# Sparse-attention layer: K and Q projections, top-k rounds and attention items put in a hand-written engine order, with output-projection weights loaded early

A Trainium2 kernel in Tile, reviewed for correctness before it was run.

## The reference

~~~python
import math
import jax, jax.numpy as jnp
from jax import lax
import numpy as np
D_MODEL = 1024
BATCH = 1
SEQ = 512
DEPTH = 2
N_MIXERS = 2
N_A = (DEPTH + 1) // 2
N_B = DEPTH // 2
MLA_HEADS = 16
MLA_Q_RANK = 512
MLA_KV_RANK = 256
MLA_NOPE = 64
MLA_ROPE = 32
MLA_V = 64
MLA_IN = MLA_Q_RANK + MLA_KV_RANK + MLA_ROPE
DSA_HEADS = 16
DSA_KV_HEADS = 4
DSA_GROUP = DSA_HEADS // DSA_KV_HEADS
DSA_HEAD_DIM = 64
IDX_HEADS = 8
IDX_DIM = 64
TOPK_MAX = 256
DSA_IN = (DSA_HEADS * DSA_HEAD_DIM + 2 * DSA_KV_HEADS * DSA_HEAD_DIM
          + IDX_HEADS * IDX_DIM + IDX_DIM + IDX_HEADS)
MEM_LEN = 256
XA_HEADS = 4
XA_HEAD_DIM = D_MODEL // XA_HEADS
FFN_HIDDEN = -(-8 * D_MODEL // (3 * 256)) * 256
REL_BUCKETS = 32
REL_MAX_DIST = 128
Q_BLOCK = 128
ROPE_BASE = 10000.0
LN_EPS = 1e-5
RMS_EPS = 1e-6
ALPHA = (2 * DEPTH) ** 0.25
BETA = (8 * DEPTH) ** -0.25
kernel_name = "hybrid_mla_dsa_deepnorm_block"
def layer_norm(x, g, b):
    x32 = x.astype(jnp.float32)
    mu = jnp.mean(x32, axis=-1, keepdims=True)
    var = jnp.mean(jnp.square(x32 - mu), axis=-1, keepdims=True)
    y = (x32 - mu) * lax.rsqrt(var + LN_EPS) * g.astype(jnp.float32) + b.astype(jnp.float32)
    return y.astype(x.dtype)
def rms_norm(x, g):
    x32 = x.astype(jnp.float32)
    y = x32 * lax.rsqrt(jnp.mean(jnp.square(x32), axis=-1, keepdims=True) + RMS_EPS)
    return (y * g.astype(jnp.float32)).astype(x.dtype)
def apply_rope(x, pos):
    r = x.shape[-1]
    inv_freq = ROPE_BASE ** (-jnp.arange(0, r, 2, dtype=jnp.float32) / r)
    ang = pos.astype(jnp.float32)[..., None] * inv_freq
    cos = jnp.cos(ang)[:, :, None, :]
    sin = jnp.sin(ang)[:, :, None, :]
    x32 = x.astype(jnp.float32)
    x1, x2 = x32[..., : r // 2], x32[..., r // 2:]
    out = jnp.concatenate([x1 * cos - x2 * sin, x1 * sin + x2 * cos], axis=-1)
    return out.astype(x.dtype)
def t5_bucket(dist):
    max_exact = REL_BUCKETS // 2
    n = jnp.maximum(dist, 0)
    nf = jnp.maximum(n, 1).astype(jnp.float32)
    large = max_exact + (jnp.log(nf / max_exact) / math.log(REL_MAX_DIST / max_exact)
                         * (REL_BUCKETS - max_exact)).astype(jnp.int32)
    large = jnp.minimum(large, REL_BUCKETS - 1)
    return jnp.where(n < max_exact, n, large)
def to_blocks(a, nb):
    return jnp.moveaxis(a.reshape(a.shape[0], nb, Q_BLOCK, *a.shape[2:]), 1, 0)
def from_blocks(a):
    a = jnp.moveaxis(a, 0, 1)
    return a.reshape(a.shape[0], a.shape[1] * a.shape[2], *a.shape[3:])
gather_rows = jax.vmap(lambda table, idx: table[idx])
def dense_causal_attention(q, k, v, scale):
    s_len = q.shape[1]
    nb = s_len // Q_BLOCK
    key_idx = jnp.arange(s_len)
    def one_block(args):
        q_blk, start = args
        logits = jnp.einsum('bqhd,bkhd->bhqk', q_blk, k).astype(jnp.float32) * scale
        q_idx = start + jnp.arange(Q_BLOCK)
        causal = key_idx[None, :] <= q_idx[:, None]
        logits = jnp.where(causal[None, None], logits, -jnp.inf)
        p = jax.nn.softmax(logits, axis=-1).astype(v.dtype)
        return jnp.einsum('bhqk,bkhd->bqhd', p, v)
    out = lax.map(one_block, (to_blocks(q, nb), jnp.arange(nb) * Q_BLOCK))
    return from_blocks(out)
def mla_mixer(x, pos, w_in, q_norm, w_uq, kv_norm, w_ukv, w_o):
    b, s, _ = x.shape
    h = x @ w_in
    c_q = h[..., :MLA_Q_RANK]
    c_kv = h[..., MLA_Q_RANK:MLA_Q_RANK + MLA_KV_RANK]
    k_rope = h[..., MLA_Q_RANK + MLA_KV_RANK:]
    q = (rms_norm(c_q, q_norm) @ w_uq).reshape(b, s, MLA_HEADS, MLA_NOPE + MLA_ROPE)
    q = jnp.concatenate([q[..., :MLA_NOPE], apply_rope(q[..., MLA_NOPE:], pos)], axis=-1)
    kv = (rms_norm(c_kv, kv_norm) @ w_ukv).reshape(b, s, MLA_HEADS, MLA_NOPE + MLA_V)
    k_nope, v = kv[..., :MLA_NOPE], kv[..., MLA_NOPE:]
    k_rope = apply_rope(k_rope[:, :, None, :], pos)
    k = jnp.concatenate([k_nope, jnp.broadcast_to(k_rope, (b, s, MLA_HEADS, MLA_ROPE))], axis=-1)
    out = dense_causal_attention(q, k, v, (MLA_NOPE + MLA_ROPE) ** -0.5)
    return out.reshape(b, s, MLA_HEADS * MLA_V) @ w_o
def dsa_mixer(x, pos, rel_bias, w_in, w_o):
    b, s, _ = x.shape
    nb = s // Q_BLOCK
    topk = min(TOPK_MAX, s // 4)
    h = x @ w_in
    o1 = DSA_HEADS * DSA_HEAD_DIM
    o2 = o1 + DSA_KV_HEADS * DSA_HEAD_DIM
    o3 = o2 + DSA_KV_HEADS * DSA_HEAD_DIM
    o4 = o3 + IDX_HEADS * IDX_DIM
    o5 = o4 + IDX_DIM
    q = h[..., :o1].reshape(b, s, DSA_HEADS, DSA_HEAD_DIM)
    k = h[..., o1:o2].reshape(b, s, DSA_KV_HEADS, DSA_HEAD_DIM)
    v = h[..., o2:o3].reshape(b, s, DSA_KV_HEADS, DSA_HEAD_DIM)
    q_idx = h[..., o3:o4].reshape(b, s, IDX_HEADS, IDX_DIM)
    k_idx = h[..., o4:o5]
    w_idx = h[..., o5:] * (IDX_HEADS ** -0.5)
    key_idx = jnp.arange(s)
    def one_block(args):
        q_blk, qi_blk, wi_blk, pos_blk, start = args
        t_idx = start + jnp.arange(Q_BLOCK)
        causal = key_idx[None, :] <= t_idx[:, None]
        dots = jnp.einsum('bqhd,bkd->bqhk', qi_blk, k_idx).astype(jnp.float32) * (IDX_DIM ** -0.5)
        score = jnp.einsum('bqh,bqhk->bqk', wi_blk.astype(jnp.float32), jax.nn.relu(dots))
        score = jnp.where(causal[None], score, -jnp.inf)
        _, sel = lax.top_k(score, topk)
        sel_ok = sel <= t_idx[None, :, None]
        k_sel = gather_rows(k, sel)
        v_sel = gather_rows(v, sel)
        pos_sel = gather_rows(pos, sel)
        qg = q_blk.reshape(b, Q_BLOCK, DSA_KV_HEADS, DSA_GROUP, DSA_HEAD_DIM)
        logits = jnp.einsum('bqngd,bqknd->bqngk', qg, k_sel).astype(jnp.float32) * (DSA_HEAD_DIM ** -0.5)
        bucket = t5_bucket(pos_blk[:, :, None] - pos_sel)
        bias = rel_bias[bucket].astype(jnp.float32)
        bias = bias.reshape(b, Q_BLOCK, topk, DSA_KV_HEADS, DSA_GROUP).transpose(0, 1, 3, 4, 2)
        logits = jnp.where(sel_ok[:, :, None, None, :], logits + bias, -jnp.inf)
        p = jax.nn.softmax(logits, axis=-1).astype(v.dtype)
        o = jnp.einsum('bqngk,bqknd->bqngd', p, v_sel)
        return o.reshape(b, Q_BLOCK, DSA_HEADS * DSA_HEAD_DIM)
    out = lax.map(one_block, (to_blocks(q, nb), to_blocks(q_idx, nb), to_blocks(w_idx, nb),
                              to_blocks(pos, nb), jnp.arange(nb) * Q_BLOCK))
    return from_blocks(out) @ w_o
def memory_cross_attention(x, mem, w_q, w_kv, w_o):
    b, s, _ = x.shape
    m = mem.shape[1]
    q = (x @ w_q).reshape(b, s, XA_HEADS, XA_HEAD_DIM)
    kv = (mem @ w_kv).reshape(b, m, 2, XA_HEADS, XA_HEAD_DIM)
    k, v = kv[:, :, 0], kv[:, :, 1]
    logits = jnp.einsum('bshd,bmhd->bhsm', q, k).astype(jnp.float32) * (XA_HEAD_DIM ** -0.5)
    p = jax.nn.softmax(logits, axis=-1).astype(v.dtype)
    o = jnp.einsum('bhsm,bmhd->bshd', p, v)
    return o.reshape(b, s, D_MODEL) @ w_o
def swiglu_ffn(x, w_in, w_down):
    h = x @ w_in
    g, u = h[..., :FFN_HIDDEN], h[..., FFN_HIDDEN:]
    return (jax.nn.silu(g) * u) @ w_down
def setup_inputs(seed: int = 0) -> dict:
    key = jax.random.key(seed)
    ks = jax.random.split(key, 24)
    f32 = jnp.float32
    def w(k, shape, fan_in, scale=1.0):
        return jax.random.normal(k, shape, f32) * (fan_in ** -0.5) * scale
    x = jax.random.normal(ks[0], (BATCH, SEQ, D_MODEL), f32)
    mem = jax.random.normal(ks[1], (BATCH, MEM_LEN, D_MODEL), f32)
    offset = jax.random.randint(ks[2], (BATCH, 1), 0, 1024, dtype=jnp.int32)
    positions = (offset + jnp.arange(SEQ, dtype=jnp.int32)[None, :]).astype(jnp.int32)
    rel_bias = jax.random.normal(ks[3], (REL_BUCKETS, DSA_HEADS), f32) * 0.5
    return {
        "x": x,
        "mem": mem,
        "positions": positions,
        "rel_bias": rel_bias,
        "mla_w_in": w(ks[4], (N_A, D_MODEL, MLA_IN), D_MODEL),
        "mla_q_norm": 1.0 + 0.01 * jax.random.normal(ks[5], (N_A, MLA_Q_RANK), f32),
        "mla_w_uq": w(ks[6], (N_A, MLA_Q_RANK, MLA_HEADS * (MLA_NOPE + MLA_ROPE)), MLA_Q_RANK),
        "mla_kv_norm": 1.0 + 0.01 * jax.random.normal(ks[7], (N_A, MLA_KV_RANK), f32),
        "mla_w_ukv": w(ks[8], (N_A, MLA_KV_RANK, MLA_HEADS * (MLA_NOPE + MLA_V)), MLA_KV_RANK),
        "mla_w_o": w(ks[9], (N_A, MLA_HEADS * MLA_V, D_MODEL), MLA_HEADS * MLA_V, BETA),
        "dsa_w_in": w(ks[10], (N_B, D_MODEL, DSA_IN), D_MODEL),
        "dsa_w_o": w(ks[11], (N_B, DSA_HEADS * DSA_HEAD_DIM, D_MODEL), DSA_HEADS * DSA_HEAD_DIM, BETA),
        "xa_w_q": w(ks[12], (DEPTH, D_MODEL, D_MODEL), D_MODEL),
        "xa_w_kv": w(ks[13], (DEPTH, D_MODEL, 2 * D_MODEL), D_MODEL),
        "xa_w_o": w(ks[14], (DEPTH, D_MODEL, D_MODEL), D_MODEL, BETA),
        "ffn_w_in": w(ks[15], (DEPTH, D_MODEL, 2 * FFN_HIDDEN), D_MODEL),
        "ffn_w_down": w(ks[16], (DEPTH, FFN_HIDDEN, D_MODEL), FFN_HIDDEN, BETA),
        "ln_g": 1.0 + 0.01 * jax.random.normal(ks[17], (DEPTH, 3, D_MODEL), f32),
        "ln_b": 0.01 * jax.random.normal(ks[18], (DEPTH, 3, D_MODEL), f32),
    }
def reference(x, mem, positions, rel_bias, mla_w_in, mla_q_norm, mla_w_uq, mla_kv_norm,
              mla_w_ukv, mla_w_o, dsa_w_in, dsa_w_o, xa_w_q, xa_w_kv, xa_w_o,
              ffn_w_in, ffn_w_down, ln_g, ln_b):
    for i in range(DEPTH):
        j = i // N_MIXERS
        if i % N_MIXERS == 0:
            y = mla_mixer(x, positions, mla_w_in[j], mla_q_norm[j], mla_w_uq[j],
                          mla_kv_norm[j], mla_w_ukv[j], mla_w_o[j])
        else:
            y = dsa_mixer(x, positions, rel_bias, dsa_w_in[j], dsa_w_o[j])
        x = layer_norm(ALPHA * x + y, ln_g[i, 0], ln_b[i, 0])
        y = memory_cross_attention(x, mem, xa_w_q[i], xa_w_kv[i], xa_w_o[i])
        x = layer_norm(ALPHA * x + y, ln_g[i, 1], ln_b[i, 1])
        y = swiglu_ffn(x, ffn_w_in[i], ffn_w_down[i])
        x = layer_norm(ALPHA * x + y, ln_g[i, 2], ln_b[i, 2])
    return x
_drawn_inputs = setup_inputs
def setup_inputs(seed=0):
    import zlib
    import numpy as np
    out = dict(_drawn_inputs(seed))
    spreads = {}
    factors = {'mla_q_norm': 8.0, 'mla_kv_norm': 8.0}
    for name, (base, spread) in spreads.items():
        noise = np.random.default_rng([zlib.crc32(name.encode()), seed]).standard_normal(out[name].shape)
        drawn = base * np.exp(spread * noise) if base else spread * noise
        out[name] = __import__('jax').numpy.asarray(drawn.astype(out[name].dtype))
    for name, factor in factors.items():
        out[name] = (out[name] * factor).astype(out[name].dtype)
    return out
~~~

## The kernel before

This version passed the check below.

Parts that the change does not touch are left out, as marked.

~~~python
import math
from contextlib import ExitStack
import numpy as np
import concourse.bass as bass
import concourse.tile as tile
from concourse import mybir
from concourse.masks import make_identity
from concourse._compat import with_exitstack
F32 = mybir.dt.float32
FR = mybir.dt.float32r
I32 = mybir.dt.int32
AF = mybir.ActivationFunctionType
ALU = mybir.AluOpType
AX = mybir.AxisListType
PSUM = bass.MemoryType.PSUM
DRAM = bass.MemoryType.DRAM
P = 128
S = 512
D = 1024
NT = S // P
NK = D // P
MEM = 256
FFN = 2816
NJ = FFN // P
FFN_GROUPS = ((0, 4), (4, 8), (8, 12), (12, 16), (16, 22))
NG = len(FFN_GROUPS) - 1
FS = FFN_GROUPS[NG][0] * P
ALPHA = 4.0 ** 0.25
LN_EPS = 1e-5
RMS_EPS = 1e-6
BIG = 2.0 ** 100
TOPK = 128
GW = 640
WARM = 8
INV_FREQ = [1.0, 0.5623413324356079, 0.3162277638912201, 0.17782793939113617,
# ... lines 36 to 38 left out
BUCKET_LO = [0, 1, 2, 3, 4, 5, 6, 7, 8, 9, 10, 11, 12, 13, 14, 15, 16, 19, 21, 24, 27, 31, 35, 40,
# ... lines 40 to 57 left out
def tile_hybrid_mla_dsa_deepnorm_block(ctx: ExitStack, tc: tile.TileContext, A: dict, out: bass.AP):
    nc = tc.nc
    cp = ctx.enter_context(tc.tile_pool(name="cp", bufs=1))
    wp = ctx.enter_context(tc.tile_pool(name="wp", bufs=5))
    tp = ctx.enter_context(tc.tile_pool(name="tp", bufs=2))
    pp = ctx.enter_context(tc.tile_pool(name="pp", bufs=4, space=PSUM))
    dp = ctx.enter_context(tc.tile_pool(name="dp", bufs=1, space=DRAM))
# ... lines 65 to 68 left out
    def t2(dt=F32, shape=(P, 512)):
        return tp.tile(list(shape), dt, tag="t2", name=nm("t2"), bufs=39)
    def t8(dt=FR, shape=(P, 4, 512)):
        return tp.tile(list(shape), dt, tag="t8", name=nm("t8"), bufs=9)
    def small(n=1):
        return tp.tile([P, n], F32, tag="sm", name=nm("sm"), bufs=32)
    def bank(tag, shape=(P, 512)):
        return pp.tile(list(shape), F32, tag=tag, name=nm("ps"))
    def split(h, l, src, eng=None):
        nc.scalar.copy(h, src)
        (eng or nc.vector).tensor_tensor(l, src, h.bitcast(F32), op=ALU.subtract)
# ... lines 80 to 83 left out
    def chunk(src, shape, eng=None):
        n = int(np.prod(shape[1:]))
        raw = wp.tile([P, 1024], F32, tag="raw", name=nm("raw"), bufs=3)
        nc.sync.dma_start(raw[:, :n], src)
        h = wp.tile([P, 1024], FR, tag="wh", name=nm("wh"))
        l = wp.tile([P, 1024], FR, tag="wl", name=nm("wl"))
# ... lines 90 to 93 left out
        return (h[:, :n].rearrange("p (k m) -> p k m", k=k), l[:, :n].rearrange("p (k m) -> p k m", k=k))
    def mm3(ps, st, mv, start, stop, more=False):
        nc.tensor.matmul(ps, st[0], mv[0], start=start, stop=False, skip_group_check=more)
        nc.tensor.matmul(ps, st[0], mv[1], start=False, stop=False, skip_group_check=more)
        nc.tensor.matmul(ps, st[1], mv[0], start=False, stop=stop, skip_group_check=more)
    ident = cp.tile([P, P], F32, name="ident")
    make_identity(nc, ident)
    warm = pp.tile([P, 512], F32, tag="b", name="warm")
    for _ in range(WARM):
        nc.tensor.matmul(warm[:, 0:P], ident, ident, start=True, stop=True)
    identr = cp.tile([P, P], FR, name="identr")
    nc.vector.tensor_copy(identr, ident)
    identn = cp.tile([P, P], FR, name="identn")
# ... lines 107 to 111 left out
    cst = cp.tile([P, 8], F32, name="cst")
    mhalf = cp.tile([P, 1], F32, name="mhalf")
    nc.gpsimd.memset(mhalf, -0.5)
    X = [None, None]
    def x_of(tt):
        return X[tt // 2][:, tt % 2]
    def load_x(src):
        for i in range(2):
            X[i] = t8(F32, (P, 2, D))
            nc.sync.dma_start(X[i], src[2 * P * i:2 * P * i + 2 * P, :].rearrange("(t p) d -> p t d", p=P))
    xsp = dp.tile([S, D], F32, name="xsp")
    scr = dp.tile([5, 16, P, GW], F32, name="scr")
    vscr = dp.tile([16, GW], F32, name="vscr")
    flag = cp.tile([1, 1], I32, name="flag")
    ones = cp.tile([P, 1], F32, name="ones")
    nc.gpsimd.memset(ones, 1.0)
    def hi_lo(src, rows, cols):
        res = []
        for op, arg in ((ALU.arith_shift_right, 16), (ALU.bitwise_and, 0xFFFF)):
# ... lines 131 to 137 left out
    raw_w = [wp.tile([P, 4, 256], F32, tag="raw", name=nm("raw"), bufs=3) for _ in range(2)]
# ... lines 139 to 147 left out
    NR, NC = 73, 7
    def general_bias():
# ... lines 150 to 168 left out
        g = nc.gpsimd
        r = nc.values_load(flag[0:1, 0:1], engines=(mybir.EngineType.Pool,), min_val=0, max_val=1)
        with tc.If(r != 0):
            pk_, pq_ = t2(I32), t2(I32)
# ... lines 173 to 177 left out
            kh, kl, qh, ql = t2(), t2(), t2(), t2()
            for src, n, h_, l_ in ((pk_, S, kh, kl), (pq_, NT, qh, ql)):
                g.tensor_copy(h_[:, :n], src.bitcast(mybir.dt.int16).rearrange("p (k two) -> p k two", two=2)[:, :n, 1])
                g.tensor_copy(l_[:, :n], src.bitcast(mybir.dt.uint16).rearrange("p (k two) -> p k two", two=2)[:, :n, 0])
            g.tensor_scalar(rel, rel, 8.0, None, op0=ALU.mult)
            d, e = t2(F32, (P, P)), t2(F32, (P, P))
            ge = [t2(F32, (P, P)), t2(F32, (P, P))]
# ... lines 185 to 187 left out
            for qt in range(NT):
                c0 = 127 + 384 - 128 * qt
                for kb in range(qt + 1):
                    ks = slice(P * kb, P * kb + P)
                    g.tensor_scalar(d, kh[:, ks], -1.0, qh[:, qt:qt + 1], op0=ALU.mult, op1=ALU.add)
                    g.tensor_scalar(e, kl[:, ks], -1.0, ql[:, qt:qt + 1], op0=ALU.mult, op1=ALU.add)
                    g.tensor_scalar(d, d, 65536.0, None, op0=ALU.mult)
                    g.tensor_tensor(d, d, e, op=ALU.add)
                    g.memset(ge[0], 1.0)
                    for b in range(32):
                        now, nxt = ge[b % 2], ge[(b + 1) % 2]
                        if b < 31:
                            g.tensor_scalar(nxt, d, float(BUCKET_LO[b + 1]), None, op0=ALU.is_ge)
                            g.tensor_tensor(now, now, nxt, op=ALU.subtract)
                        for c in range(4):
                            dst = acc[c] if b == 0 else tmp
                            g.tensor_tensor(dst, now.unsqueeze(1).broadcast_to((P, 4, P)),
                                            relv[:, b, 4 * c:4 * c + 4].unsqueeze(2).broadcast_to((P, 4, P)), op=ALU.mult)
                            if b:
                                g.tensor_tensor(acc[c], acc[c], tmp, op=ALU.add)
                    for c in range(4):
                        g.dma_start(scr[1 + qt, 4 * c:4 * c + 4, :, c0 + P * kb:c0 + P * kb + P].rearrange("h p k -> p h k"),
                                    acc[c])
        yield
    def bias_table():
# ... lines 213 to 219 left out
        for oh, (lo, hi) in zip(ohs, cols):
            pb = bank("a")
            nc.tensor.matmul(pb[0:16, 0:hi - lo], relb[0:32, 0:16], oh[0:32, 0:hi - lo], start=True, stop=True)
            vb = t2()
            nc.scalar.mul(vb[0:16, 0:hi - lo], pb[0:16, 0:hi - lo], 8.0)
# ... lines 225 to 230 left out
    def rstd_of(var, scale, eps):
        a = small()
        nc.gpsimd.tensor_scalar(a, var, scale, eps, op0=ALU.mult, op1=ALU.add)
        b = small()
        nc.gpsimd.tensor_tensor(b, a, mhalf, op=ALU.pow)
        return b
    def k_of(tiles, k):
        h, l = tiles[k // 4]
        return h[:, k % 4], l[:, k % 4]
    def load_ln(i, j):
        gb = t8(F32, (P, 2, D))
        nc.sync.dma_start(gb[:, 0], A["ln_g"][i, j:j + 1].broadcast_to((P, D)))
        nc.sync.dma_start(gb[:, 1], A["ln_b"][i, j:j + 1].broadcast_to((P, D)))
        return gb
    LASTS = (((0, 512), (512, 1024)), ((0, 704), (704, 1024)))
    TAIL = ((0, 256), (256, 512))
    class Norm:
        def __init__(self, gb, last=False, spill=False):
            self.gb, self.last, self.spill = gb, last, spill
            self.stats = {}
            self.XT = None if last else [(t8(), t8()) for _ in range(2)]
        def stat(self, tt, n, c0=0, c1=512):
            if tt not in self.stats:
# ... lines 254 to 258 left out
        def finish(self, tt):
# ... lines 260 to 262 left out
            if self.last:
                for (c0, c1), eng in zip(LASTS[tt == NT - 1], (nc.vector, nc.gpsimd)):
                    sl = slice(c0, c1)
                    nc.vector.scalar_tensor_tensor(x_of(tt)[:, sl], x_of(tt)[:, sl], mv[:, 0:1], self.gb[:, 0, sl],
                                                   op0=ALU.subtract, op1=ALU.mult)
                for (c0, c1), eng in zip(LASTS[tt == NT - 1], (nc.vector, nc.gpsimd)):
                    sl = slice(c0, c1)
                    if eng is nc.vector:
                        eng.scalar_tensor_tensor(x_of(tt)[:, sl], x_of(tt)[:, sl], rs, self.gb[:, 1, sl],
                                                 op0=ALU.mult, op1=ALU.add)
                    else:
                        nc.scalar.mul(x_of(tt)[:, sl], x_of(tt)[:, sl], rs)
                        eng.tensor_tensor(x_of(tt)[:, sl], x_of(tt)[:, sl], self.gb[:, 1, sl], op=ALU.add)
                    nc.sync.dma_start(out[P * tt:P * tt + P, sl], x_of(tt)[:, sl])
                return
            for n in range(2):
                sl = slice(512 * n, 512 * n + 512)
                nc.vector.scalar_tensor_tensor(x_of(tt)[:, sl], x_of(tt)[:, sl], mv[:, 0:1], self.gb[:, 0, sl],
                                               op0=ALU.subtract, op1=ALU.mult)
                nc.vector.scalar_tensor_tensor(x_of(tt)[:, sl], x_of(tt)[:, sl], rs, self.gb[:, 1, sl],
                                               op0=ALU.mult, op1=ALU.add)
                pt = bank("b", (P, 4, P))
                for k in range(4):
                    nc.tensor.transpose(pt[:, k], x_of(tt)[:, 512 * n + P * k:512 * n + P * k + P], ident)
                h, l = self.XT[n]
                split(h[:, :, P * tt:P * tt + P], l[:, :, P * tt:P * tt + P], pt)
            if self.spill:
                nc.sync.dma_start(xsp[P * tt:P * tt + P, :], x_of(tt))
    def residual(ps, tt, n, first, c0=0, c1=512):
        x = x_of(tt)[:, 512 * n + c0:512 * n + c1]
        ps = ps[:, c0:c1]
        if first:
            nc.vector.scalar_tensor_tensor(x, x, ALPHA, ps, op0=ALU.mult, op1=ALU.add)
        else:
            nc.vector.tensor_tensor(x, x, ps, op=ALU.add)
    def out_proj(src, w, kc, norm, first):
        nk = 2 * kc
        for n in range(2):
            ws = [chunk(w(n, c), (P, 2, 512)) for c in range(kc)] if n else None
            if n == 0:
                ps = [bank("b") for _ in range(NT)]
                for c in range(kc):
                    wh, wl = chunk(w(n, c), (P, 2, 512))
                    for i in range(2):
                        k = 2 * c + i
                        sh, sl = src(k)
                        for tt in range(NT):
                            ts_ = slice(P * tt, P * tt + P)
                            mm3(ps[tt], (sh[:, ts_], sl[:, ts_]), (wh[:, i], wl[:, i]), k == 0, k == nk - 1)
                for tt in range(NT):
                    residual(ps[tt], tt, n, first)
                    if norm:
                        norm.stat(tt, n)
            else:
                for tt in range(NT):
                    ts_ = slice(P * tt, P * tt + P)
                    parts = TAIL if norm.last and tt == NT - 1 else ((0, 512),)
                    for c0, c1 in parts:
                        p1 = bank("b")
                        for k in range(nk):
                            sh, sl = src(k)
                            wh, wl = ws[k // 2]
                            mm3(p1[:, c0:c1], (sh[:, ts_], sl[:, ts_]), (wh[:, k % 2, c0:c1], wl[:, k % 2, c0:c1]), k == 0, k == nk - 1)
                        if tt and c0 == 0:
                            norm.finish(tt - 1)
                        residual(p1, tt, n, first, c0, c1)
                        norm.stat(tt, n, c0, c1)
                norm.finish(NT - 1)
    HALVES = ((0, 256), (256, 512))
    def proj(ps, w, XT, cols):
        for k in range(NK):
            xh, xl = k_of(XT, k)
            mm3(ps[:, cols[0]:cols[1]], (w[0][:, k], w[1][:, k]),
                (xh[:, cols[0]:cols[1]], xl[:, cols[0]:cols[1]]), k == 0, k == NK - 1)
    def proj_tiles(ws, XT, halves):
        pss = [bank("a") for _ in ws]
        if halves:
            for cols in HALVES:
                for ps, w in zip(pss, ws):
                    proj(ps, w, XT, cols)
        else:
            for ps, w in zip(pss, ws):
                proj(ps, w, XT, (0, 512))
        return pss
    class Softmax:
        def __init__(self, parts):
            self.parts = parts
            self.nb, self.sm = small(4), small(4)
        def exp(self, i, src, scale, in1=None):
            Sx, nb = self.parts[i], self.nb[:, i:i + 1]
            if in1 is not None:
                nc.vector.tensor_tensor_reduce(out=Sx, in0=src, in1=in1, op0=ALU.add, op1=ALU.min,
                                               scale=-scale, scalar=3e38, accum_out=nb)
                src, scale = Sx, -1.0
            else:
                nc.vector.tensor_reduce(nb, src, axis=AX.X, op=ALU.max)
                nc.vector.tensor_scalar(nb, nb, -scale, None, op0=ALU.mult)
            nc.scalar.activation(Sx, src, AF.Exp, bias=nb, scale=scale, accum_out=self.sm[:, i:i + 1])
        def bcast(self, dst):
            rc = small(4)
            nc.vector.reciprocal(rc, self.sm)
            nc.gpsimd.tensor_copy(dst, rc.unsqueeze(2).broadcast_to((P, 4, 64)))
            return self.parts
        def normalise(self):
            rc = small(4)
            nc.vector.reciprocal(rc, self.sm)
            for i, Sx in enumerate(self.parts):
                nc.vector.tensor_scalar(Sx, Sx, rc[:, i:i + 1], None, op0=ALU.mult)
            return self.parts
    def ts_of(tt):
        return slice(P * tt, P * tt + P)
    XT = [(t8(), t8()) for _ in range(2)]
    ckv8 = t8()
    ckv = (ckv8[:, 0:2], ckv8[:, 2:4])
    cq = (t8(), t8())
    def trig():
        posf, ang, kk = t2(), t2(), t2()
        nc.vector.tensor_copy(posf, posi)
        nc.vector.tensor_scalar(ang, posf, cst[:, 0:1], None, op0=ALU.mult)
        two_pi = 2 * math.pi
        pieces = []
        rest = two_pi
        for _ in range(2):
            e = math.frexp(rest)[1]
            q = math.ldexp(math.floor(math.ldexp(rest, 11 - e)), e - 11)
            pieces.append(q)
            rest -= q
        pieces.append(rest)
        MAGIC = 1.5 * 2.0 ** 23
        for sh in (20, 10, 0):
            s = 2.0 ** sh
            if sh:
                nc.vector.tensor_scalar(kk, ang, 1.0 / (two_pi * s), MAGIC, op0=ALU.mult, op1=ALU.add)
            else:
                nc.vector.tensor_scalar(kk, ang, 1.0 / two_pi, cst[:, 1:2], op0=ALU.mult, op1=ALU.add)
                nc.vector.tensor_scalar(kk, kk, MAGIC, None, op0=ALU.add)
            nc.vector.tensor_scalar(kk, kk, MAGIC, None, op0=ALU.subtract)
            for q in pieces:
                nc.vector.scalar_tensor_tensor(ang, kk, -q * s, ang, op0=ALU.mult, op1=ALU.add)
            yield
        nc.vector.tensor_scalar(ang, ang, cst[:, 2:3], math.pi, op0=ALU.add, op1=ALU.min)
        nc.vector.tensor_scalar(ang, ang, -math.pi, None, op0=ALU.max)
        nc.scalar.activation(TK, ang, AF.Sin)
        nc.vector.tensor_copy(T0[64:96], TK[0:32])
        nc.scalar.copy(T0[96:128], TK[64:96])
        nc.vector.tensor_copy(T1[0:32], TK[0:32])
        nc.scalar.copy(T1[32:64], TK[64:96])
        yield
    TK, T0, T1 = t2(), t2(), t2()
    nc.gpsimd.memset(T0[0:64], 1.0)
    nc.gpsimd.memset(T1[64:128], 1.0)
    ps2 = [bank("b") for _ in range(NT)]
    for c in range(4):
        h, l = XT[c // 2]
        rx, rw = raw_x[c // 2], raw_w[c // 2]
        if c % 2 == 0:
            wh = wp.tile([P, 4, 256], FR, tag="wh", name=nm("wh"))
            wl = wp.tile([P, 4, 256], FR, tag="wl", name=nm("wl"))
        step = 1 if c == 0 else 2
        for i in range(0, 2, step):
            k0 = 2 * (c % 2) + i
            split(h[:, k0:k0 + step], l[:, k0:k0 + step], rx[:, k0:k0 + step])
            if c % 2 == 0:
                sw = slice(2 * i, 2 * i + 2 * step)
                split(wh[:, sw], wl[:, sw], rw[:, sw])
        for i in range(2):
            k = 2 * c + i
            xh, xl = k_of(XT, k)
            for tt in range(NT):
                ts_ = ts_of(tt)
                mm3(ps2[tt][:, 0:256], (xh[:, ts_], xl[:, ts_]), (wh[:, k % 4], wl[:, k % 4]), k == 0, k == NK - 1)
    gq, gkv = t2(), t2()
# ... lines 435 to 456 left out
    MSC = 96.0 ** -0.5
    wts = {}
    V = {}
    OF = {}
# ... lines 461 to 528 left out
    def mla_scores(h, q):
# ... lines 530 to 533 left out
        for qt in range(NT):
            n = P * (qt + 1)
            N = max(n, 256)
# ... lines 537 to 541 left out
    def mla_t(h, sx):
# ... lines 543 to 547 left out
        PT = []
# ... lines 549 to 591 left out
    for h in range(16):
        PT = mla_t(h, Ss.pop(h))
# ... lines 594 to 606 left out
    def load_mem():
        m = []
        for c in range(2):
            raw = wp.tile([P, 4, 256], F32, tag="raw", name=nm("raw"), bufs=3)
# ... lines 611 to 634 left out
    def cross(i, XT, m, kv0):
        OT = []
        kvs = {0: kv0}
        def q_proj(hd):
            ws = [chunk(A["xa_q"][i, 2 * hd + dt], (P, NK, P)) for dt in range(2)]
            pq = proj_tiles(ws, XT, hd == 0)
            Q = []
# ... lines 642 to 657 left out
        def pv(hd, sx):
            Ss = sx.normalise()
            Vt = kvs[hd][1]
            PT = []
# ... lines 662 to 676 left out
        Q = q_proj(0)
        for hd in range(4):
            Ss = scores(hd, Q)
            if hd < 3:
                Q = q_proj(hd + 1)
# ... lines 682 to 684 left out
    def sp_operands(e, o):
# ... lines 686 to 698 left out
        return {"A11": (a11[:, lo], a11[:, hi]), "A12": (oh[:, lo], ol[:, lo]), "A22": (oh[:, hi], ol[:, hi]),
                "S1": (s12h[:, lo], s12l[:, lo]), "S2": (s12h[:, hi], s12l[:, hi]),
                "S3": (s34h[:, lo], s34l[:, lo]), "S4": (s34h[:, hi], s34l[:, hi])}
    def sp_weights(src):
        r1, r2, r3 = t8(F32), t8(F32), t8(F32)
        nc.sync.dma_start(r1, src[:, 0:4])
# ... lines 705 to 713 left out
    def sp_steps(pairs, W, touched):
        c1, c2 = [bank("b"), bank("b")], [bank("b"), bank("b")]
        def radd(ps, tt, n):
# ... lines 717 to 719 left out
            else:
                nc.vector.scalar_tensor_tensor(x, x, ALPHA, ps, op0=ALU.mult, op1=ALU.add)
                touched.add((tt, n))
        prods = (("A11", "B11", c1, True, (0, 0)), ("A12", "B21", c2, True, (0, 0)),
                 ("S2", "T2", c1, False, (0, 1)), ("S1", "T1", c2, True, (2, 1)),
                 ("S4", "B22", c2, False, (0, 1)), ("S3", "T3", c1, False, (2, 1)),
                 ("A22", "T4", c1, False, (2, 0)))
        for op, wn, ps, start, (t0, n) in prods:
            h = wp.tile([P, 1024], FR, tag="wh", name=nm("wh"))
            l = wp.tile([P, 1024], FR, tag="wl", name=nm("wl"))
            split(h, l, W[wn])
            if wn == "B21":
                nc.gpsimd.tensor_tensor(W["B21"], W["B21"], W["T2"], op=ALU.subtract)
                W["T4"] = W["B21"]
            yield
            for t in range(2):
                ts_ = slice(P * t, P * t + P)
                for i, pr in enumerate(pairs):
                    cs = slice(512 * i, 512 * i + 512)
                    mm3(ps[t], (pr[op][0][:, ts_], pr[op][1][:, ts_]), (h[:, cs], l[:, cs]),
                        start and i == 0, i == len(pairs) - 1, not start)
                radd(ps[t], t0 + t, n)
            yield
    def ffn(i, XT, norm_of, between=None):
# ... lines 744 to 750 left out
        H = []
        for gi, (j0, j1) in enumerate(FFN_GROUPS):
            last = gi == len(FFN_GROUPS) - 1
            if between:
                next(between, None)
            pairs = []
            if not last:
                W = sp_weights(A["ffn_dg"][i, gi])
            for j in range(j0, j1, 2):
                if j == 0:
                    pss = proj_tiles([chunk(A["ffn_in"][i, jj, gu], (P, NK, P)) for jj in (j, j + 1) for gu in range(2)],
                                     XT, True)
                    eo = [gate(pss[2 * jj], pss[2 * jj + 1]) for jj in range(2)]
                else:
                    eo = []
                    for jj in (j, j + 1):
                        pgu = []
                        for gu in range(2):
                            w = chunk(A["ffn_in"][i, jj, gu], (P, NK, P))
                            next(steps, None)
                            ps = bank("a")
                            proj(ps, w, XT, (0, 512))
                            next(steps, None)
                            pgu.append(ps)
                        eo.append(gate(*pgu))
                if last:
                    for sg in eo:
                        hh = (t2(FR), t2(FR))
                        split(hh[0], hh[1], sg)
                        H.append(hh)
                else:
                    pairs.append(sp_operands(*eo))
            if not last:
                steps = sp_steps(pairs, W, touched)
        norm = norm_of()
        out_proj(lambda k: H[k], lambda n, c: A["ffn_dl"][i, n, c], len(H) // 2, norm, False)
        return norm
    mem = load_mem()
    norm = Norm(load_ln(0, 0))
    out_proj(lambda k: OTs[k], lambda n, c: A["mla_o"][n, c], 4, norm, True)
    kv0 = xa_kv(0, 0, mem)
    OT = cross(0, norm.XT, mem, kv0)
    norm = Norm(load_ln(0, 1))
    out_proj(lambda k: OT[k], lambda n, c: A["xa_o"][0, n, c], 4, norm, True)
    norm = ffn(0, norm.XT, lambda: Norm(load_ln(0, 2), spill=True), general_bias())
    r = nc.values_load(flag[0:1, 0:1], engines=(mybir.EngineType.SP,), min_val=0, max_val=1)
    XT = norm.XT
    def stack_q(ps, QA, QB):
        nc.scalar.copy(QA[0:64], ps[0:64])
        nc.scalar.copy(QB[64:128], ps[64:128])
        nc.vector.tensor_tensor(QA[64:128], ps[0:64], QA[0:64].bitcast(F32), op=ALU.subtract)
        nc.vector.tensor_tensor(QB[0:64], ps[64:128], QB[64:128].bitcast(F32), op=ALU.subtract)
    wvs = [chunk(A["w_vi"][:, 264 * k0:264 * k1], (P, k1 - k0, 264)) for k0, k1 in ((0, 3), (3, 6), (6, 8))]
    VD = t8(FR, (P, 4, 4, P))
    wi = cp.tile([P, NT, 8], F32, name="wi")
    for tt in range(NT):
        pv = bank("a")
        ts_ = slice(P * tt, P * tt + P)
        for k in range(NK):
            xh, xl = k_of(XT, k)
            w = wvs[k // 3]
            mm3(pv[:, 0:264], (xh[:, ts_], xl[:, ts_]), (w[0][:, k % 3], w[1][:, k % 3]), k == 0, k == NK - 1)
        pv4 = pv[:, 0:256].rearrange("p (g d) -> p g d", g=4)
        split(VD[:, tt, :, 0:64], VD[:, tt, :, 64:128], pv4)
        nc.vector.tensor_scalar(wi[:, tt], pv[:, 256:264], 8.0 ** -0.5, None, op0=ALU.mult)
    (pk,) = proj_tiles([chunk(A["w_ki"], (P, NK, P))], XT, False)
    KIA, KIB = t2(FR), t2(FR)
    split(KIA, KIB, pk)
    masks = [None] + [t2() for _ in range(1, NT)]
    for j in range(4):
        (pq,) = proj_tiles([chunk(A["w_qi"][j], (P, NK, P))], XT, False)
        qi = (t2(FR), t2(FR))
        stack_q(pq, qi[0], qi[1])
        for qt in range(1, NT):
            n = P * (qt + 1)
            ts_ = slice(P * qt, P * qt + P)
            acc = masks[qt]
            for e in range(2):
                h = 2 * j + e
                ps = bank("b")
                nc.tensor.matmul(ps[:, :n], qi[e][:, ts_], KIA[:, :n], start=True, stop=False)
                nc.tensor.matmul(ps[:, :n], qi[e][:, ts_], KIB[:, :n], start=False, stop=True)
                rl = t2()
                nc.scalar.activation(rl[:, :n], ps[:, :n], AF.Relu, scale=0.125)
                if h == 0:
                    nc.vector.tensor_scalar(acc[:, :n], rl[:, :n], wi[:, qt, 0:1], None, op0=ALU.mult)
                else:
                    nc.vector.scalar_tensor_tensor(acc[:, :n], rl[:, :n], wi[:, qt, h:h + 1], acc[:, :n],
                                                   op0=ALU.mult, op1=ALU.add)
            if j == 3:
                nc.gpsimd.affine_select(out=acc[:, n - P:n], in_=acc[:, n - P:n], pattern=[[-1, P]],
                                        compare_op=ALU.is_ge, fill=-1e30, base=0, channel_multiplier=1)
    mk0f = t2()
    nc.gpsimd.memset(mk0f[:, 0:256], 0.0)
    nc.gpsimd.affine_select(out=mk0f[:, 0:256], in_=mk0f[:, 0:256], pattern=[[-1, 256]],
                            compare_op=ALU.is_ge, fill=-BIG, base=0, channel_multiplier=1)
    MK = t8()
    nc.vector.tensor_copy(MK[:, 0, 0:256], mk0f[:, 0:256])
    masks[0] = MK[:, 0]
    NTK, NTI = 4, 2
    KA, KB = [], []
    for j in range(2):
        (pk,) = proj_tiles([chunk(A["w_k"][j], (P, NK, P), nc.gpsimd)], XT, False)
        kt_ = t8()
        for e in range(2):
            ka, kb = kt_[:, 2 * e], kt_[:, 2 * e + 1]
            src = pk[64 * e:64 * e + 64]
            nc.scalar.copy(ka[64 * e:64 * e + 64], src)
            nc.scalar.copy(ka[64 - 64 * e:128 - 64 * e], src)
            ref = ka[64 * e:64 * e + 64].bitcast(F32)
            nc.vector.tensor_tensor(kb[64 * e:64 * e + 64], src, ref, op=ALU.subtract)
            nc.scalar.copy(kb[64 - 64 * e:128 - 64 * e], kb[64 * e:64 * e + 64].bitcast(F32))
            KA.append(ka)
            KB.append(kb)
    def topk(qt, its):
        n = P * (qt + 1)
        acc = masks[qt]
        for it in its:
            m8 = tp.tile([P, 8], F32, tag="m8", name=nm("m8"), bufs=4)
            nc.vector.max(out=m8, in_=acc[:, :n])
            nc.vector.match_replace(out=acc[:, :n], in_to_replace=m8, in_values=acc[:, :n], imm_value=-3e38)
        if its[-1] < TOPK // 8 - 1:
            return
        mk = MK[:, qt]
        nc.vector.tensor_scalar(mk[:, :n], acc[:, :n], -2e38, -BIG, op0=ALU.is_gt, op1=ALU.mult)
        masks[qt] = mk
    todo = [(qt, [i]) for qt in range(1, NT) for i in range(TOPK // 8)]
    Q = []
    for j in range(8):
        for _ in range(NTK):
            topk(*todo.pop(0))
        (pq,) = proj_tiles([chunk(A["w_q"][j], (P, NK, P), nc.gpsimd)], XT, False)
        if j < 4:
            if j % 2 == 0:
                qt8 = t8()
            qa, qb = qt8[:, 2 * (j % 2)], qt8[:, 2 * (j % 2) + 1]
        else:
            qa, qb = t2(FR), t2(FR)
        stack_q(pq, qa, qb)
        Q += [qa, qb]
    OTd = [(t2(FR), t2(FR)) for _ in range(NK)]
    def dsa_scores(qt, g):
        n = P * (qt + 1)
        N = max(n, 256)
        ts_ = slice(P * qt, P * qt + P)
        c0 = 127 + 384 - 128 * qt
        bt = t8(F32, (P, 4, 512))
        nc.sync.dma_start(bt[:, :, 0:n],
                          scr[bass.ds(r * (1 + qt), 1), 4 * g:4 * g + 4, :, c0:c0 + n].rearrange("a h p k -> p (a h) k"))
        sx = Softmax([bt[:, i, 0:n] for i in range(4)])
        for i in range(4):
            ps = bank("b")
            nc.tensor.matmul(ps[:, :N], identr, masks[qt][:, :N], start=True, stop=False)
            nc.tensor.matmul(ps[:, :N], Q[4 * g + i][:, ts_], KA[g][:, :N], start=False, stop=False)
            nc.tensor.matmul(ps[:, :N], Q[4 * g + i][:, ts_], KB[g][:, :N], start=False, stop=True)
            sx.exp(i, ps[:, :n], 0.125, bt[:, i, 0:n])
        return sx
    def dsa_t(qt, g, sx):
        rb = t2(F32, (P, 4, 64))
        Ss = sx.bcast(rb)
        PT = []
        for kb in range(qt + 1):
            pt = bank("a")
            for i in range(4):
                if qt < 2:
                    nc.tensor.matmul(pt[:, P * i:P * i + P], Ss[i][:, P * kb:P * kb + P], ident, start=(i == 0), stop=(i == 3))
                else:
                    nc.tensor.transpose(pt[:, P * i:P * i + P], Ss[i][:, P * kb:P * kb + P], ident)
            Ph, Pl = t2(FR), t2(FR)
            (split_pe if qt < 2 else split)(Ph, Pl, pt)
            PT.append((Ph, Pl))
        return rb, PT
    def dsa_pv(qt, g, rb, PT):
        ts_ = slice(P * qt, P * qt + P)
        po = bank("a")
        for kb in range(qt + 1):
            nc.tensor.matmul(po, VD[:, kb, g], PT[kb][0], start=(kb == 0), stop=False)
            nc.tensor.matmul(po, VD[:, kb, g], PT[kb][1], start=False, stop=(kb == qt))
        tmp = t2()
        nc.scalar.copy(tmp[0:64], po[64:128])
        OF = t2(F32, (P, 2, P))
        ov = po[0:64].rearrange("p (i j q) -> p i j q", j=2, q=P)
        tv = tmp[0:64].rearrange("p (i j q) -> p i j q", j=2, q=P)
        for e in range(2):
            nc.vector.tensor_tensor(OF[64 * e:64 * e + 64], ov[:, :, e], tv[:, :, e], op=ALU.add)
        pr_ = bank("a", (P, 2, P))
        for i in range(2):
            nc.tensor.transpose(pr_[:, i], rb[:, 2 * i:2 * i + 2].rearrange("p a b -> p (a b)"), ident)
        nc.vector.tensor_tensor(OF, OF, pr_, op=ALU.mult)
        for i in range(2):
            oh_, ol_ = OTd[2 * g + i]
            split(oh_[:, ts_], ol_[:, ts_], OF[:, i])
    items = [(qt, g) for qt in range(NT) for g in range(4)]
    LA = 12
    Ss, PT = {}, {}
    def run_s(i):
        if i < 16:
            Ss[i] = dsa_scores(*items[i])
    def run_t(i):
        PT[i] = dsa_t(*items[i], Ss.pop(i))
    run_s(0)
    run_s(1)
    run_t(0)
    for i in range(16):
        a = 1 if i < LA else 0
        if i != LA:
            run_s(i + 1 + a)
            run_t(i + a)
        dsa_pv(*items[i], *PT.pop(i))
        for _ in range(NTI):
            if todo:
                topk(*todo.pop(0))
    load_x(xsp)
    mem = load_mem()
    norm = Norm(load_ln(1, 0))
    out_proj(lambda k: OTd[k], lambda n, c: A["dsa_o"][n, c], 4, norm, True)
    kv0 = xa_kv(1, 0, mem)
    OT = cross(1, norm.XT, mem, kv0)
    norm = Norm(load_ln(1, 1))
    out_proj(lambda k: OT[k], lambda n, c: A["xa_o"][1, n, c], 4, norm, True)
    ffn(1, norm.XT, lambda: Norm(load_ln(1, 2), last=True))
def _fm(w):
    k, m = w.shape
    return w.reshape(k // P, P, m // P, P).transpose(2, 1, 0, 3).reshape(m // P, P, k)
def _tm(w, kk, n):
    k, m = w.shape
    return w.reshape(k // (P * kk), kk, P, m // n, n).transpose(3, 0, 2, 1, 4).reshape(m // n, k // (P * kk), P, kk * n)
def _quarters(w):
    w = w.reshape(NG, 2, 2, P, 2, 512)
    q = [w[:, :, a, :, b].transpose(0, 2, 1, 3) for a, b in ((0, 0), (0, 1), (1, 1), (1, 0))]
    return np.concatenate(q, 2)
def layout(inputs):
    I = {k: np.asarray(v) for k, v in inputs.items()}
    f = {}
    x = I["x"][0]
    f["x"] = x
    f["xT"] = x.T.reshape(4, 2, P, S).transpose(0, 2, 1, 3).reshape(4, P, 1024)
    f["memT"] = I["mem"][0].T.reshape(2, 4, P, MEM).transpose(0, 2, 1, 3).reshape(2, P, 1024)
    f["positions"] = I["positions"]
    f["rel_bias"] = I["rel_bias"]
    w = I["mla_w_in"][0]
    f["w_cq"] = _tm(w[:, :512], 2, 512)[0]
    f["w_ckv"] = _tm(w[:, 512:768], 4, 256)[0]
    kr = w[:, 768:800]
    ksw = np.concatenate([kr[:, 16:], kr[:, :16]], 1)
    f["w_kr"] = _fm(np.concatenate([kr, kr, ksw, ksw], 1))[0]
    uq = I["mla_w_uq"][0].reshape(512, 16, 96)
    cols = []
    for h in range(16):
        nope, rope = uq[:, h, :64], uq[:, h, 64:]
        rs = [rope, rope[:, 16:], rope[:, :16]]
        cols += [nope] + rs if h % 2 == 0 else rs + [nope]
    uq = np.concatenate(cols, 1)
    f["w_uq"] = uq.reshape(4, P, 8, 256).transpose(2, 1, 0, 3).reshape(8, P, 1024)
# ... lines 1005 to 1010 left out
    w = I["dsa_w_in"][0]
    f["w_q"] = _fm(w[:, :1024])
    f["w_k"] = _fm(w[:, 1024:1280])
    f["w_vi"] = np.concatenate([w[:, 1280:1536], w[:, 2112:2120]], 1).reshape(8, P, 264).transpose(1, 0, 2).reshape(P, 8 * 264)
    f["w_qi"] = _fm(w[:, 1536:2048])
    f["w_ki"] = _fm(np.concatenate([w[:, 2048:2112], w[:, 2048:2112]], 1))[0]
    f["dsa_o"] = _tm(I["dsa_w_o"][0], 2, 512)
    f["xa_q"] = np.stack([_fm(I["xa_w_q"][i]) for i in range(2)])
    f["xa_k"] = np.stack([_fm(I["xa_w_kv"][i][:, :1024]) for i in range(2)])
# ... lines 1020 to 1028 left out
def kernel(**inputs):
    import concourse.bacc as _bacc
    from concourse.bass_utils import run_bass_kernel_spmd as _run
    f = layout(inputs)
    nc = _bacc.Bacc("TRN2", target_bir_lowering=False, num_devices=1)
    arrays = {f"in_{k}_dram": v for k, v in f.items()}
    A = {k: nc.dram_tensor(f"in_{k}_dram", v.shape, mybir.dt.from_np(v.dtype), kind="ExternalInput").ap()
         for k, v in f.items()}
    out = nc.dram_tensor("out_0_dram", (S, D), F32, kind="ExternalOutput").ap()
# ... lines 1038 to 1042 left out
~~~

## The change

The change interleaves the layer-1 K and Q projections, the top-k rounds and the 16 attention items in an explicit order, and holds PE, DVE and Activation to that order with `tc.manual_schedule`. Weight chunks are prepared three steps ahead, and each projection's evacuation is traced one step after its matmuls. Top-k rounds are handed out by a time budget. Some splits and copies move to GpSimd, and the first half of the output projection's weights is prepared in the trips `i` = 8 to 11 of the item loop so that `out_proj` can start at once.

~~~diff
--- before.py
+++ after.py
@@ -294,16 +294,16 @@
         if first:
             nc.vector.scalar_tensor_tensor(x, x, ALPHA, ps, op0=ALU.mult, op1=ALU.add)
         else:
             nc.vector.tensor_tensor(x, x, ps, op=ALU.add)
-    def out_proj(src, w, kc, norm, first):
+    def out_proj(src, w, kc, norm, first, ready=()):
         nk = 2 * kc
         for n in range(2):
             ws = [chunk(w(n, c), (P, 2, 512)) for c in range(kc)] if n else None
             if n == 0:
                 ps = [bank("b") for _ in range(NT)]
                 for c in range(kc):
-                    wh, wl = chunk(w(n, c), (P, 2, 512))
+                    wh, wl = ready[c] if ready else chunk(w(n, c), (P, 2, 512))
                     for i in range(2):
                         k = 2 * c + i
                         sh, sl = src(k)
                         for tt in range(NT):
@@ -846,23 +846,8 @@
                             compare_op=ALU.is_ge, fill=-BIG, base=0, channel_multiplier=1)
     MK = t8()
     nc.vector.tensor_copy(MK[:, 0, 0:256], mk0f[:, 0:256])
     masks[0] = MK[:, 0]
-    NTK, NTI = 4, 2
-    KA, KB = [], []
-    for j in range(2):
-        (pk,) = proj_tiles([chunk(A["w_k"][j], (P, NK, P), nc.gpsimd)], XT, False)
-        kt_ = t8()
-        for e in range(2):
-            ka, kb = kt_[:, 2 * e], kt_[:, 2 * e + 1]
-            src = pk[64 * e:64 * e + 64]
-            nc.scalar.copy(ka[64 * e:64 * e + 64], src)
-            nc.scalar.copy(ka[64 - 64 * e:128 - 64 * e], src)
-            ref = ka[64 * e:64 * e + 64].bitcast(F32)
-            nc.vector.tensor_tensor(kb[64 * e:64 * e + 64], src, ref, op=ALU.subtract)
-            nc.scalar.copy(kb[64 - 64 * e:128 - 64 * e], kb[64 * e:64 * e + 64].bitcast(F32))
-            KA.append(ka)
-            KB.append(kb)
     def topk(qt, its):
         n = P * (qt + 1)
         acc = masks[qt]
         for it in its:
@@ -874,21 +859,42 @@
         mk = MK[:, qt]
         nc.vector.tensor_scalar(mk[:, :n], acc[:, :n], -2e38, -BIG, op0=ALU.is_gt, op1=ALU.mult)
         masks[qt] = mk
     todo = [(qt, [i]) for qt in range(1, NT) for i in range(TOPK // 8)]
-    Q = []
-    for j in range(8):
-        for _ in range(NTK):
+    def rounds(us):
+        while todo and us > 0:
+            us -= (0.85, 1.19, 1.45)[todo[0][0] - 1]
             topk(*todo.pop(0))
-        (pq,) = proj_tiles([chunk(A["w_q"][j], (P, NK, P), nc.gpsimd)], XT, False)
+    ordered = ctx.enter_context(ExitStack())
+    KA, KB, Q = [], [], []
+    def kq_weight(s_):
+        return chunk(A["w_k"][s_] if s_ < 2 else A["w_q"][s_ - 2], (P, NK, P), nc.gpsimd)
+    def k_post(ps):
+        kt_ = t8()
+        for e in range(2):
+            ka, kb = kt_[:, 2 * e], kt_[:, 2 * e + 1]
+            rows, other = slice(64 * e, 64 * e + 64), slice(64 - 64 * e, 128 - 64 * e)
+            nc.scalar.copy(ka[rows], ps[rows])
+            nc.vector.tensor_tensor(kb[rows], ps[rows], ka[rows].bitcast(F32), op=ALU.subtract)
+            nc.gpsimd.tensor_copy(ka[other], ka[rows].bitcast(F32))
+            nc.gpsimd.tensor_copy(kb[other], kb[rows].bitcast(F32))
+            KA.append(ka)
+            KB.append(kb)
+    q8 = []
+    def q_post(j, ps):
         if j < 4:
             if j % 2 == 0:
-                qt8 = t8()
-            qa, qb = qt8[:, 2 * (j % 2)], qt8[:, 2 * (j % 2) + 1]
+                q8.append(t8())
+            qa, qb = q8[-1][:, 2 * (j % 2)], q8[-1][:, 2 * (j % 2) + 1]
         else:
             qa, qb = t2(FR), t2(FR)
-        stack_q(pq, qa, qb)
-        Q += [qa, qb]
+        f = t2()
+        nc.scalar.copy(qb[64:128], ps[64:128])
+        nc.vector.tensor_tensor(qb[0:64], ps[64:128], qb[64:128].bitcast(F32), op=ALU.subtract)
+        nc.scalar.copy(f[0:64], ps[0:64])
+        nc.scalar.copy(qa[0:64], ps[0:64])
+        nc.gpsimd.tensor_tensor(qa[64:128], f[0:64], qa[0:64].bitcast(F32), op=ALU.subtract)
+        Q.extend((qa, qb))
     OTd = [(t2(FR), t2(FR)) for _ in range(NK)]
     def dsa_scores(qt, g):
         n = P * (qt + 1)
         N = max(n, 256)
@@ -938,33 +944,49 @@
             nc.tensor.transpose(pr_[:, i], rb[:, 2 * i:2 * i + 2].rearrange("p a b -> p (a b)"), ident)
         nc.vector.tensor_tensor(OF, OF, pr_, op=ALU.mult)
         for i in range(2):
             oh_, ol_ = OTd[2 * g + i]
-            split(oh_[:, ts_], ol_[:, ts_], OF[:, i])
+            nc.gpsimd.tensor_copy(oh_[:, ts_], OF[:, i])
+            nc.gpsimd.tensor_tensor(ol_[:, ts_], OF[:, i], oh_[:, ts_].bitcast(F32), op=ALU.subtract)
     items = [(qt, g) for qt in range(NT) for g in range(4)]
     LA = 12
     Ss, PT = {}, {}
     def run_s(i):
         if i < 16:
             Ss[i] = dsa_scores(*items[i])
     def run_t(i):
         PT[i] = dsa_t(*items[i], Ss.pop(i))
-    run_s(0)
+    wo = []
+    kqw = [kq_weight(s_) for s_ in range(3)]
+    ordered.enter_context(tc.manual_schedule(engines={mybir.EngineType.PE, mybir.EngineType.DVE, mybir.EngineType.Activation}))
+    done = None
+    for s_ in range(10):
+        if done:
+            done()
+        if s_ + 3 < 10:
+            kqw.append(kq_weight(s_ + 3))
+        rounds(4.0 if s_ < 3 else 4.4)
+        if s_ == 9:
+            run_s(0)
+        (ps_,) = proj_tiles([kqw[s_]], XT, False)
+        done = (lambda ps=ps_: k_post(ps)) if s_ < 2 else (lambda j=s_ - 2, ps=ps_: q_post(j, ps))
+    done()
     run_s(1)
     run_t(0)
     for i in range(16):
         a = 1 if i < LA else 0
         if i != LA:
             run_s(i + 1 + a)
             run_t(i + a)
         dsa_pv(*items[i], *PT.pop(i))
-        for _ in range(NTI):
-            if todo:
-                topk(*todo.pop(0))
+        rounds(1.0)
+        if 7 < i < 12:
+            wo.append(chunk(A["dsa_o"][0, i - 8], (P, 2, 512), nc.gpsimd))
+    ordered.close()
     load_x(xsp)
     mem = load_mem()
     norm = Norm(load_ln(1, 0))
-    out_proj(lambda k: OTd[k], lambda n, c: A["dsa_o"][n, c], 4, norm, True)
+    out_proj(lambda k: OTd[k], lambda n, c: A["dsa_o"][n, c], 4, norm, True, wo)
     kv0 = xa_kv(1, 0, mem)
     OT = cross(1, norm.XT, mem, kv0)
     norm = Norm(load_ln(1, 1))
     out_proj(lambda k: OT[k], lambda n, c: A["xa_o"][1, n, c], 4, norm, True)
~~~

## The check

The check is the build for the chip, then a run in the instruction-level simulator with its race detector on. The run must end, and the outputs must be finite and agree with the reference within bounds. The ways it can end:

A. it passes
B. a data race: two accesses to the same memory (SBUF, PSUM or DRAM) that nothing orders, a PSUM bank conflict among them
C. a semaphore race: a wait that different increments can meet, or an increment or clear that is not ordered with a wait and can change what the wait sees
D. deadlock or hang: instructions wait on each other for ever, whether the build finds the cycle, the simulator stops, or the run times out
E. NaN or inf turns up in an output or on the way
F. wrong values: finite, but they differ from the reference by more than the check allows
G. a read of memory that was never written or still holds another tile's data, or an access out of bounds
H. the build refuses the kernel: no space, an operand or instruction that the hardware rules do not allow, or a check of the builder such as low-precision accumulation
I. the chip stops the program with an error

## The review, before the run

**SBUF slots of tag `t8` (least trusted).** The tag has `bufs=9`. Tiles that are live when the Q projections run:
- `XT = norm.XT`: 4 tiles, two (h, l) pairs. Every `proj` reads all of them through `k_of`, up to the projection of `s_ == 9`.
- `VD`: 1, written before and read by every `dsa_pv`.
- `MK`: 1, first written by `nc.vector.tensor_copy(MK[:, 0, 0:256], ...)`, read by `dsa_scores`.
- `kt_` from `k_post`: 2.
- `q8`: one at j = 0 and one at j = 2.

The sum is 4+1+1+2+2 = 10, one more than the slots. X was spilled and `gb` is dead, so neither adds to the count, and nothing else frees a slot.

The old code had the same demand but no forced order. There, `pq` for j = 2 and j = 3 could sit in two of the four "a" banks. Projections j = 4..7, which evacuate into `t2`, went ahead through the other two. XT then died and the second `qt8` got its slot.

The new code removes that escape. `q_post(2)` is traced at the top of `s_ == 5`. Its first instruction, `nc.scalar.copy(qb[64:128], ps[64:128])`, is the first write of the tenth tile, so Activation must wait for a slot. Only XT can free one, after the matmuls of `s_ == 9`. Two independent chains stop PE from getting there:
- Weights: `kq_weight(8)` and `kq_weight(9)` are traced at `s_` = 5 and 6, after `q_post(2)`. The split's `nc.scalar.copy(h, src)` is queued behind the blocked copy.
- Banks: `proj_tiles` takes `bank("a")`, which has 4 bufs. The results of `s_` = 4, 5, 6 and 7 fill all four, because every later `q_post` is also behind the blocked copy. Projection 8 has no bank.

Activation therefore waits for XT, XT waits for PE, and PE waits for Activation. With strict order on all three engines this is a cycle, which the build should report as a slot deadlock.

**The `bt` tile of `run_s(0)`.** It would be an eleventh `t8`, but it alone would not lock. PE needs only four "b" banks before projection 9, and `kqw[9]` would already be prepared.

**Tag `t2`, 39 slots.** The peak is `run_t(12)` before `dsa_pv(11)`: 8 for Q, 16 for `OTd`, 7 for item 11 and 9 for item 12, which is 40. Only the last `Pl` waits. PE can still issue item 11's matmuls, which frees six tiles. Tight, but safe.

**Tags `wh`/`wl`, 5 slots.** At most four chunks are live in the projection loop. `wo` holds four until `out_proj`, with no other user of the tag between. Safe.

**Top-k timing.** The budgets give 15 rounds by `s_ == 2`. They finish qt=1 at `s_ == 3`, finish qt=2 at `s_ == 7`, and leave 11 rounds of qt=3 done at `s_ == 9`. The last five finish at i = 4, and `run_s(12)` is traced at i = 10. Every `masks[qt]` is the finished `MK` slice before use.

**Closures.** The lambdas bind `ps` and `j` by default arguments. Safe.

**Values.** `q_post` builds the same hi and lo halves as `stack_q`, with `f` as an SBUF copy because GpSimd cannot read PSUM. `k_post` fills the same four half-tiles. The GpSimd split of `OF` rounds through an FR output like the old one. All GpSimd operands are in SBUF. `wo` uses the same `A["dsa_o"][0, c]` chunks.

**Races.** Semaphores for the new GpSimd copies come from the tracked tile accesses. No raw waits were added.

Chances: A 0.08, B 0.01, C 0.01, D 0.84, E 0.005, F 0.02, G 0.01, H 0.02, I 0.005.

Forecast: D

## The result

The version deadlocked.

~~~text
DeadlockException: Deadlock detected!
Tile t8_1610_11154 (needed by I-11156, InstTensorCopy from kernel.py::891) is waiting for a slot of tag 't8' of pool 'tp' (bufs=9); all of that tag's slots are held by t8_1386_10062, t8_1387_10063, t8_1388_10064, t8_1389_10065, t8_1449_10402, t8_1536_10860, t8_1571_10944, t8_1581_10999, t8_1591_11054.
Tile raw_1873_12176 (needed by I-12177, InstDMACopy from kernel.py::87) is waiting for a slot of tag 'raw' of pool 'wp' (bufs=3); all of that tag's slots are held by raw_1612_11161, raw_1621_11210, raw_1848_12091.
If the tiles on a line above must be live at the same time, raise bufs= for their tag or give some of them another tag.
  line 1060, in kernel: with tile.TileContext(nc) as tc:
~~~

## The repair

A later version passed the same check. Against the failing version:

~~~diff
--- before.py
+++ after.py
@@ -875,38 +875,41 @@
             rows, other = slice(64 * e, 64 * e + 64), slice(64 - 64 * e, 128 - 64 * e)
             nc.scalar.copy(ka[rows], ps[rows])
             nc.vector.tensor_tensor(kb[rows], ps[rows], ka[rows].bitcast(F32), op=ALU.subtract)
             nc.gpsimd.tensor_copy(ka[other], ka[rows].bitcast(F32))
             nc.gpsimd.tensor_copy(kb[other], kb[rows].bitcast(F32))
             KA.append(ka)
             KB.append(kb)
     q8 = []
     def q_post(j, ps):
-        if j < 4:
-            if j % 2 == 0:
+        if j < 2:
+            if j == 0:
                 q8.append(t8())
-            qa, qb = q8[-1][:, 2 * (j % 2)], q8[-1][:, 2 * (j % 2) + 1]
+            qa, qb = q8[0][:, 2 * j], q8[0][:, 2 * j + 1]
         else:
             qa, qb = t2(FR), t2(FR)
         f = t2()
         nc.scalar.copy(qb[64:128], ps[64:128])
         nc.vector.tensor_tensor(qb[0:64], ps[64:128], qb[64:128].bitcast(F32), op=ALU.subtract)
         nc.scalar.copy(f[0:64], ps[0:64])
         nc.scalar.copy(qa[0:64], ps[0:64])
         nc.gpsimd.tensor_tensor(qa[64:128], f[0:64], qa[0:64].bitcast(F32), op=ALU.subtract)
         Q.extend((qa, qb))
-    OTd = [(t2(FR), t2(FR)) for _ in range(NK)]
+    OTd = []
+    def new_outputs():
+        o8 = t8()
+        OTd.extend([(o8[:, 0], o8[:, 1]), (o8[:, 2], o8[:, 3])] + [(t2(FR), t2(FR)) for _ in range(NK - 2)])
     def dsa_scores(qt, g):
         n = P * (qt + 1)
         N = max(n, 256)
         ts_ = slice(P * qt, P * qt + P)
         c0 = 127 + 384 - 128 * qt
-        bt = t8(F32, (P, 4, 512))
+        bt = t8(F32, (P, 4, 512)) if qt else t2(F32, (P, 4, P))
         nc.sync.dma_start(bt[:, :, 0:n],
                           scr[bass.ds(r * (1 + qt), 1), 4 * g:4 * g + 4, :, c0:c0 + n].rearrange("a h p k -> p (a h) k"))
         sx = Softmax([bt[:, i, 0:n] for i in range(4)])
         for i in range(4):
             ps = bank("b")
             nc.tensor.matmul(ps[:, :N], identr, masks[qt][:, :N], start=True, stop=False)
             nc.tensor.matmul(ps[:, :N], Q[4 * g + i][:, ts_], KA[g][:, :N], start=False, stop=False)
             nc.tensor.matmul(ps[:, :N], Q[4 * g + i][:, ts_], KB[g][:, :N], start=False, stop=True)
             sx.exp(i, ps[:, :n], 0.125, bt[:, i, 0:n])
@@ -966,18 +969,19 @@
             kqw.append(kq_weight(s_ + 3))
         rounds(4.0 if s_ < 3 else 4.4)
         if s_ == 9:
             run_s(0)
         (ps_,) = proj_tiles([kqw[s_]], XT, False)
         done = (lambda ps=ps_: k_post(ps)) if s_ < 2 else (lambda j=s_ - 2, ps=ps_: q_post(j, ps))
     done()
     run_s(1)
     run_t(0)
+    new_outputs()
     for i in range(16):
         a = 1 if i < LA else 0
         if i != LA:
             run_s(i + 1 + a)
             run_t(i + a)
         dsa_pv(*items[i], *PT.pop(i))
         rounds(1.0)
         if 7 < i < 12:
             wo.append(chunk(A["dsa_o"][0, i - 8], (P, 2, 512), nc.gpsimd))
~~~

## Which parts matter

Each of these was run through the same check:

- only the part of the repair at lines 884 to 887 (from `if j < 4:`) of the failing version: passed the check
- only the part of the repair at lines 897 to 897 (from `OTd = [(t2(FR), t2(FR)) for _ in range(NK)]`) of the failing version: was refused by the build ("IndexError: list index out of range /   line 1064, in kernel: tile_hybrid_mla_dsa_deepnorm_block(tc, A, out) /   line 983, in tile_hybrid_mla_dsa_deepnorm_block: dsa_pv(*items[i], *PT.pop(i))")
- only the part of the repair at lines 903 to 903 (from `bt = t8(F32, (P, 4, 512))`) of the failing version: deadlocked, as before

## Why

The fault is one slot too few in tag `t8`, combined with an order that no longer lets the later projections run around it.

**Who waits.** In the failing version, line 891 is `nc.scalar.copy(qb[64:128], ps[64:128])` in `q_post`. It is the first write to a `q8` tile, so that tile takes its slot there. Tile names come from a running counter, which gives the trips:
- `t8_1386` to `t8_1389` are the four tiles of `XT`, `t8_1449` is `VD` and `t8_1536` is `MK`.
- After `MK` come 16 `OTd` tiles, nine names for three chunks, three for `kq_weight(3)`, five `m8` tiles and one bank. That makes `t8_1571` the tile of `k_post` in the trip `s_ == 1`.
- The same count gives `t8_1581` for the second `k_post` and `t8_1591` for `q_post(0)`.
- `t8_1610` is then `q_post(2)`, traced at the top of the trip `s_ == 5`.

So 4+1+1+2+1 = 9 tiles hold all nine slots, and the second `q8` tile is the tenth.

**Code order.** The waiter stands in trip 5. The only holders that can end soon are the four of `XT`, and their last readers are the projection matmuls of trip 9. `VD`, `MK`, the K tiles and the first `q8` tile are all read later, in the attention items. The waiter therefore comes first in code, and the release it needs comes after it.

**Why PE cannot reach trip 9.** `tc.manual_schedule` keeps PE, DVE and Activation in code order.
- `kq_weight(8)` and `kq_weight(9)` are traced in trips 5 and 6, after the blocked copy. The printed `split` starts with `nc.scalar.copy(h, src)`, so their preparation is queued behind it on Activation. That `chunk` calls `split` is inferred, because those lines are left out.
- Every later `q_post` also begins with a copy on Activation. The projection results of trips 4 to 7 therefore fill the four "a" banks, and projection 8 has none.

The message's second line fits the first chain. `raw_1612` and `raw_1621` are, by the counter, the raw tiles of `kq_weight(8)` and `kq_weight(9)`, loaded but never released. The next chunks in code are those of `wo`, so `raw_1848` and `raw_1873` are its first two; their loads run on SP, which is not held to the order. The `raw` wait is a consequence and not a second cause.

**The repair.** Lines 884 to 887 alone passed the check. With `if j < 2:` only one `q8` tile exists, and Q for j = 2 and 3 moves to `t2`. No tenth `t8` tile is then written by Activation before trip 9. This cures the cycle: the demand itself drops.

The change to `bt` alone deadlocked as before, so `bt` was not the cause. It is the tenth tile in the version that passed with only lines 884 to 887 changed, and the wait for it there is harmless.

The `OTd` part alone was refused with an IndexError because the list was left empty without the `new_outputs()` call. It says nothing about the deadlock. It moves four tiles from `t2` to `t8`, which offsets the four that Q adds, but it was not needed to pass.

**Not settled.** The old code had the same ten `t8` tiles and passed. That the free scheduler ran later projections first is the likely reason, but its order is not shown. The new code without `tc.manual_schedule`, or with `bufs=10`, was not run.

## On a chip

The build stops with `DeadlockException`, so no program reaches a chip. If the same order and slots were forced onto one, Activation and PE would wait on each other without end; the Trainium skill's page "Debugging Trainium Hangs" lists an unsatisfiable set of dependencies or semaphore waits as a cause of kernel hangs.

## The review in hindsight

The review was right in both the letter and the mechanism. The deciding step was the sum "4+1+1+2+2 = 10, one more than the slots", followed by placing the tenth tile's first write at the top of `s_ == 5` and the last read of `XT` at `s_ == 9`. The tool's nine holders match its list tile for tile.

Counting alone would not have been enough, since the passing version had the same demand. The review asked what the forced order removed, and traced both the weights and the banks that PE would need to get to trip 9.

Its claim that `bt` "alone would not lock" is borne out by the version without the second `q8` tile, which passed with `bt` left in `t8`. That changing `bt` alone did not help shows a different thing: the cycle does not need `bt`.

One small gap: tag `raw`, with three slots, was not examined. The loads for `wo` run ahead on SP behind weights that cannot be split, which is the second line of the message. This does not alter the cause.

## What to carry to other kernels

When a change pins engines to code order, recount every tag's live tiles against `bufs=`, because a demand above the slot count that passed under free scheduling may no longer pass. For each tile beyond the last slot, find its first write, find the last read of the tile that must free the slot, and check that nothing which that last read needs sits, on a pinned engine, behind that write or behind an instruction that waits for it. A tile over the count need not lock: `bt` did not, because the releasing matmuls could still be reached. When the message names several tags, place each tile in the code before choosing which one to change.
